# A change to a kernel

A Trainium2 kernel in raw Bass. Each change is traced through the code before it is run; then its result is given, and at the end why.

## The inputs

From the reference program:

~~~python
D_MODEL = 1024
BATCH = 1
SEQ = 256
DEPTH = 1
N_FOX_HEADS = 8
FOX_HEAD_DIM = 64
FOX_WIDTH = N_FOX_HEADS * FOX_HEAD_DIM
N_DIFF_HEADS = 4
DIFF_QK_DIM = 64
DIFF_V_DIM = 2 * DIFF_QK_DIM
DIFF_QK_WIDTH = N_DIFF_HEADS * 2 * DIFF_QK_DIM
DIFF_WIDTH = N_DIFF_HEADS * DIFF_V_DIM
MIX_WIDTH = FOX_WIDTH + DIFF_WIDTH
IN_SIZES = (FOX_WIDTH, FOX_WIDTH, FOX_WIDTH, N_FOX_HEADS,
            DIFF_QK_WIDTH, DIFF_QK_WIDTH, DIFF_WIDTH)
IN_WIDTH = sum(IN_SIZES)
IN_SPLITS = tuple(int(v) for v in np.cumsum(IN_SIZES)[:-1])
ROPE_THETA = 500000.0
ROPE_DIM = DIFF_QK_DIM // 4
D_FF = 2816
FFN_RESIDUAL_WEIGHT = 0.5
Q_BLOCK = 128
RMS_EPS = 1e-6
DEPTH_2 = 2
HEAD_DIM = 64
ROT_DIM = HEAD_DIM // 4
NORM_EPS = 1e-6
SB_HEADS = 4
NSA_HEADS = 8
NSA_GROUPS = 2
NSA_HPG = NSA_HEADS // NSA_GROUPS
NSA_CMP_LEN = 32
NSA_CMP_STRIDE = 16
NSA_CMP_HIDDEN = 2 * HEAD_DIM
NSA_SEL_LEN = 64
NSA_SEL_N = 16
NSA_WINDOW = 512
NSA_FORCED_SCORE = 1.0e4
DSA_HEADS = 4
DSA_IDX_HEADS = 8
def setup_inputs(seed=0):
    out = dict(first_inputs(seed))
    for name, value in second_inputs(seed + 1).items():
        if name != "x":
            out[name + "_2"] = value
    return out
def setup_inputs(seed=0):
    import zlib
    import numpy as np
    out = dict(_drawn_inputs(seed))
    spreads = {}
    factors = {'ffn1_post_g': 3.334,
     'mix_post_g': 3.116,
     'fox_forget_b': 8.0,
     'diff_lambda_q1': 8.0,
     'diff_subln_g': 3.782,
     'ffn2_pre_g': 4.312,
     'ffn2_post_g': 5.721,
     'ffn1_norm_2': 5.329,
     'mix_norm_2': 3.568,
     'nsa_q_norm_2': 8.0,
     'nsa_k_norm_2': 8.0,
     'nsa_cmp_pe_2': 3.966,
     'dsa_q_norm_2': 8.0,
     'dsa_k_norm_2': 8.0,
     'ffn2_norm_2': 6.838}
    for name, (base, spread) in spreads.items():
        noise = np.random.default_rng([zlib.crc32(name.encode()), seed]).standard_normal(out[name].shape)
        drawn = base * np.exp(spread * noise) if base else spread * noise
        out[name] = jnp.asarray(drawn.astype(out[name].dtype))
    for name, factor in factors.items():
        out[name] = (out[name] * factor).astype(out[name].dtype)
    return out
~~~

## The kernel

This version passes the check below. Parts that the changes do not touch are left out, as marked.

~~~python
from contextlib import ExitStack
import numpy as np
import concourse.bass as bass
from concourse import mybir
F32 = mybir.dt.float32
F32R = mybir.dt.float32r
BF16 = mybir.dt.bfloat16
ALU = mybir.AluOpType
ACT = mybir.ActivationFunctionType
AX = mybir.AxisListType
P = 128
S = 256
NT = S // P
D = 1024
KC = D // P
# ... lines 16 to 18 left out
UNIT = 2048
RAW_SLOTS = 3
W_SLOTS = 4
# ... lines 22 to 30 left out
        self.eng, self.sem, self.n = eng, sem, 0
# ... lines 32 to 36 left out
def const_arrays():
    j = np.arange(P)[:, None]
    t = np.arange(P)[None, :]
    cols = {}
# ... lines 41 to 46 left out
    cols["causal"] = np.concatenate([(t > j) * NEG, np.zeros((P, P)), (t > j) * NEG], axis=1)
# ... lines 48 to 51 left out
    pos = np.arange(S)
    for name, dim in (("16", 16), ("8", 8)):
        c, s = rope(pos, dim)
        for nm, v in (("cos", c), ("sin", s)):
            cols[nm + name] = v.reshape(NT, P, dim // 2).transpose(1, 0, 2).reshape(P, -1)
    nc_blocks = S // 16 - 1
    c, s = rope(np.arange(nc_blocks) * 16 + 31, 16)
    for nm, v in (("coscmp", c), ("sincmp", s)):
        full = np.zeros((P, 8))
        full[:2 * nc_blocks] = np.tile(v, (2, 1))
        cols[nm] = full
    end = np.arange(nc_blocks) * 16 + 31
    vis = (end[None, None, :] <= (np.arange(NT)[None, :, None] * P + np.arange(P)[:, None, None]))
    cols["cmpvis"] = (vis * 1.0).reshape(P, -1)
    cols["cmpbias"] = ((~vis) * NEG).reshape(P, -1)
# ... lines 67 to 69 left out
    cols["headdiag"] = bd
    place, at = {}, 0
    for name, v in cols.items():
# ... lines 73 to 75 left out
    table = np.concatenate([v for v in cols.values()] + [(j >= t) * NEG, fold], axis=1).astype(np.float32)
    return table, place
def build(nc, A, place, out):
    with ExitStack() as ctx:
        sems = {}
        def sem(name):
            if name not in sems:
                sems[name] = ctx.enter_context(nc.semaphore(name))
            return sems[name]
        def sb(name, shape, dt=F32):
            return ctx.enter_context(nc.sbuf_tensor(name, shape, dt))
        raw = [sb(f"raw{i}", [P, UNIT]) for i in range(RAW_SLOTS)]
        w_hi = [sb(f"w_hi{i}", [P, UNIT], F32R) for i in range(W_SLOTS)]
        w_lo = [sb(f"w_lo{i}", [P, UNIT], F32R) for i in range(W_SLOTS)]
        aT = sb("aT", [P, 2, KC, S], F32R)
        aT_hi, aT_lo = aT[:, 0], aT[:, 1]
        act_hi = [sb(f"act_hi{i}", [P, 2, S], F32R) for i in range(2)]
        act_lo = [sb(f"act_lo{i}", [P, 2, S], F32R) for i in range(2)]
        x = sb("x", [P, NT, D])
        tmp = sb("tmp", [P, 2176])
        qk_t = sb("qk_t", [P, 16, S])
        consts = sb("consts", [P, max(a + w for a, w in place.values())])
        cbf = sb("cbf", [P, 2 * P], BF16)
        gains = sb("gains", [P, NGAIN, KC])
# ... lines 100 to 102 left out
        oT_hi, oT_lo = (sb(f"oT_{i}", [P, 4, S], F32R) for i in ("hi", "lo"))
# ... lines 104 to 106 left out
        forget_hi, forget_lo = (sb(f"forget_{i}", [P, KC * 8], F32R) for i in ("hi", "lo"))
        ps = ctx.enter_context(nc.psum_tensor("ps", [P, 8, 512], F32))
# ... lines 109 to 111 left out
        gate_t, up_t = (tmp[:, c:c + 2 * S].rearrange("p (f s) -> p f s", f=2) for c in (2 * S, 4 * S))
        rstd_rows = p_buf[:, :, :, :].rearrange("p a b c -> p (a b c)")[:, D:D + S]
# ... lines 114 to 119 left out
        ident_bf = cbf[:, 0:P]
        notpast_bf = cbf[:, P:2 * P]
# ... lines 122 to 131 left out
        def tp(q):
            return ps[:, 4 + q, :].rearrange("p (c s) -> p c s", c=4)
        def tmp_quarter(q):
            return tmp[:, q * 512:(q + 1) * 512].rearrange("p (c s) -> p c s", c=4)
        def a_quarter(a, q):
            t, c = q // 2, 4 * (q % 2)
            return a[:, c:c + 4, t * P:(t + 1) * P]
        raw_loaded = [sem(f"raw_loaded{i}") for i in range(RAW_SLOTS)]
        hi_ready, lo_ready, unit_used = sem("hi_ready"), sem("lo_ready"), sem("unit_used")
        gu_t0_done, silu_ready, act_ready = sem("gu_t0_done"), sem("silu_ready"), sem("act_ready")
        act_t_done = sem("act_t_done")
        act_hi_ready, act_lo_ready = sem("act_hi_ready"), sem("act_lo_ready")
        gu_done, gu_summed, gate_scaled = sem("gu_done"), sem("gu_summed"), sem("gate_scaled")
        rstd_rows_done, rstd_rows_ready = sem("rstd_rows_done"), sem("rstd_rows_ready")
        ss_ready, rstd_ready, x_ready = sem("ss_ready"), sem("rstd_ready"), sem("x_ready")
        tp_done, tmp_ready = sem("tp_done"), sem("tmp_ready")
        half_ready, post_scaled = sem("half_ready"), sem("post_scaled")
        aT_hi_ready, aT_ready = sem("aT_hi_ready"), sem("aT_ready")
        edge_hi, edge_lo, edge_loaded, ident_loaded = (sem("edge_hi"), sem("edge_lo"), sem("edge_loaded"),
                                                       sem("ident_loaded"))
        first_loaded, const_loaded, gain_loaded, stored = (sem("first_loaded"), sem("const_loaded"),
                                                           sem("gain_loaded"), sem("stored"))
        x_loaded = [sem(f"x_loaded{t}") for t in range(NT)]
        phases = PLAN[FIRST_STAGE:STAGES]
        n_units = 0
        n_b = n_item = n_block = n_mix2 = 0
        n_t = n_post = steps = 0
        n_x = -2 * NT
        info = []
        for ph in phases:
            ph = dict(ph)
            ph["u0"], ph["t0"], ph["x0"], ph["s0"], ph["post0"] = n_units, n_t, n_x, steps, n_post
# ... lines 164 to 169 left out
            ph["index"] = len(info)
# ... lines 171 to 180 left out
        for prev, ph in zip([None] + info, info + [None]):
# ... lines 182 to 189 left out
        def load(sp, n, src, slot=None):
            k = n % RAW_SLOTS if slot is None else slot
            if slot is not None or n >= RAW_SLOTS:
                sp.wait_ge(lo_ready, n - (RAW_SLOTS - 1))
# ... lines 194 to 196 left out
            dst = raw[k][:, 0:width]
            if len(src.shape) == 3:
                dst = dst.rearrange("p (a b) -> p a b", a=src.shape[1])
            sp.dma_start(dst, src).then_inc(raw_loaded[k], 16)
        def split_hi(act, n, like=None, loads=None):
            k, w = (n if like is None else like) % RAW_SLOTS, (n if like is None else like) % W_SLOTS
            if like is None and n >= n_units:
                return
            act.wait_ge(raw_loaded[k], raw_count(n) if loads is None else 16 * loads)
            if like is not None or n >= W_SLOTS:
                act.wait_ge(unit_used, n - (W_SLOTS - 1))
            nc.scalar.activation(w_hi[w][:, :], raw[k][:, :], ACT.Copy).then_inc(hi_ready, 1)
        def split_lo(dve, n, like=None):
            k, w = (n if like is None else like) % RAW_SLOTS, (n if like is None else like) % W_SLOTS
            if like is None and n >= n_units:
                return
            dve.wait_ge(hi_ready, n + 1)
            nc.vector.tensor_tensor(w_lo[w][:, :], raw[k][:, :], w_hi[w][:, :].bitcast(F32), ALU.subtract)\
# ... lines 215 to 228 stand in the diff
        def column(c):
            return stats[:, c:c + 1]
        def rstd(ph, t):
            return column(ph["pre_c"][t])
        def rstd_scaled(ph, t):
            return column(32 + ph["pre_c"][t])
        def rstd_root(ph, t):
            return column(64 + 2 * ph["post0"] + t)
        def second_sum(ph, t):
            return column(70 + 2 * ph["post0"] + t)
        def wait_x(eng, ph, t, h):
            if ph["index"] == 0:
# ... lines 241 to 250 left out
        def pool_power(pool, chain, c, second):
            if second is None:
                chain(nc.gpsimd.tensor_scalar(column(c), column(c), EPS, None, ALU.add))
            else:
                chain(nc.gpsimd.tensor_scalar(column(c), column(c), second, EPS, ALU.add, ALU.add))
# ... lines 256 to 261 left out
        def pool_pre(pool, chain, ph, t):
            c = ph["pre_c"][t]
            pool.wait_ge(ss_ready, NT * ph["index"] + t + 1)
# ... lines 265 to 276 left out
                    pool_pre(pool, chain, ph, t)
        def wait_rstd(eng, ph, t):
            eng.wait_ge(rstd_ready, ph["pre_c"][t] + 1)
        def pe_transpose_quarter(pe, q, src):
            for c in range(4):
                k = 4 * (q % 2) + c
                last = nc.tensor.transpose(tp(q)[:, c, :], src[:, q // 2, k * P:(k + 1) * P], ident)
            last.then_inc(tp_done, 1)
        def pe_transpose_x(pe, ph, t):
# ... lines 286 to 306 stand in the diff
            else:
                eng.wait_ge(half_ready, 3 * ph["index"] + 2 * t + h + 1)
        def half(h):
            return slice(h * 512, (h + 1) * 512)
        def acc_half(t, h):
            return ps[:, 2 * t + h, :]
        def act_post(act, ph, t, h):
            c = ph["post_c"][t]
            scale = rstd_root(ph, t) if ph["kind"] == "ffn" else ROOT_D
# ... lines 316 to 318 left out
        def dve_residual(dve, ph, t):
            for h in range(2):
                wait_output(dve, ph, t, h)
                weight = rstd_scaled(ph, t) if ph["kind"] == "ffn" else ph["weight"]
                nc.vector.scalar_tensor_tensor(x[:, t, half(h)], acc_half(t, h), weight, x[:, t, half(h)],
                                               ALU.mult, ALU.add).then_inc(x_ready, 1)
        def dve_post_gain(dve, ph, t, h):
            dve.wait_ge(sem("post_squared"), 4 * ph["post0"] + 2 * t + h + 1)
            dst, gain = xn[:, t, half(h)], post_gain[:, half(h)]
            if ph["kind"] == "ffn":
                ins = nc.vector.scalar_tensor_tensor(dst, acc_half(t, h), rstd_scaled(ph, t), gain, ALU.mult, ALU.mult)
            else:
                ins = nc.vector.tensor_tensor(dst, acc_half(t, h), gain, ALU.mult)
            ins.then_inc(post_scaled, 1)
        def dve_post_residual(dve, ph, t):
            dve.wait_ge(rstd_ready, ph["post_c"][t] + 1)
            for h in range(2):
                dve.wait_ge(post_scaled, 4 * ph["post0"] + 2 * t + h + 1)
                nc.vector.scalar_tensor_tensor(x[:, t, half(h)], xn[:, t, half(h)], column(ph["post_c"][t]),
# ... lines 338 to 360 stand in the diff
            posts = prev["post"]
            if posts:
                act_post(act, prev, 0, 0)
                act_post(act, prev, 0, 1)
            if ph is None:
                return
            if posts:
                act_post(act, prev, 1, 0)
            act_transposed(act, ph["t0"], 0)
            if posts:
                act_post(act, prev, 1, 1)
            split_hi(act, prev["u_end"] + 2)
            act_prenorm(act, ph, 0)
            act_transposed(act, ph["t0"], 1)
            split_hi(act, prev["u_end"] + 3)
            act_prenorm(act, ph, 1)
        def dve_boundary(dve, prev, ph):
# ... lines 378 to 384 left out
            if ph:
                if prev["kind"] == "mix2":
                    split_lo(dve, prev["u_end"])
                    split_lo(dve, prev["u_end"] + 1)
                dve_transposed(dve, ph["t0"], 0, ph["gain"])
                dve_aT_lo(dve, ph["t0"], 0)
# ... lines 391 to 394 left out
            else:
                dve_residual(dve, prev, 1)
            if ph:
                if not prev["post"]:
                    split_lo(dve, prev["u_end"] + 2)
                dve_transposed(dve, ph["t0"], 1, ph["gain"])
                dve_aT_lo(dve, ph["t0"], 1)
                if prev["post"]:
# ... lines 403 to 427 stand in the diff
                    load(sp, 3 * s + (u0 + d), w[bass.ds(3 * s + d, 1)].rearrange("a p f -> p (a f)"),
                         slot=(u0 + d) % RAW_SLOTS)
            load(sp, u0 + 3 * STEPS - 1, w[3 * STEPS - 1])
# ... lines 431 to 445 stand in the diff
                nc.tensor.matmul(dst, aT_hi[:, a, toks], lo[:, k, :], start=False, stop=False)
                if not late:
                    last = nc.tensor.matmul(dst, aT_lo[:, a, toks], hi[:, k, :], start=False, stop=a == KC - 1)
            if late:
                pe.wait_ge(aT_ready, q)
                for k in range(KC // 2):
                    last = nc.tensor.matmul(dst, aT_lo[:, k, toks], hi[:, k, :], start=False, stop=False)
            return last
        def pe_gate_up(pe, ph, s, like, between=None):
# ... lines 455 to 457 left out
            for kh in range(2):
                d = kh - 1
                pe.wait_ge(lo_ready, 3 * s + (u0 + d + 1))
                slot = (3 * like + u0 + d) % W_SLOTS
                hi, lo = (w.rearrange("p (k f) -> p k f", k=KC // 2) for w in (w_hi[slot][:, :], w_lo[slot][:, :]))
                for j, c in enumerate((0, STEP_F, P, STEP_F + P)):
                    dst = gu_bank(like, j)
                    for k in range(KC // 2):
                        a = kh * (KC // 2) + k
                        nc.tensor.matmul(dst, hi[:, k, c:c + P], aT[:, :, a, :], start=a == 0, stop=a == KC - 1,
                                         skip_group_check=True)
                    for k in range(KC // 2):
                        a = kh * (KC // 2) + k
                        mm = nc.tensor.matmul(dst[:, 0, :], lo[:, k, c:c + P], aT_hi[:, a, :], start=False,
                                              stop=a == KC - 1, skip_group_check=True)
                    if kh == 1 and j < 3:
                        mm.then_inc(gu_done, 1)
                mm.then_inc(unit_used, 1)
                if kh == 0 and between:
                    between()
        def wait_block(eng, ph, s, j):
            if j < 3:
                eng.wait_ge(gu_done, 3 * s + (3 * ph["n0"] + j + 1))
            else:
                eng.wait_ge(unit_used, 3 * s + (ph["u0"] + 1))
# ... lines 483 to 487 left out
        def pe_rstd_rows(pe, ph):
            for t in range(NT):
                wait_rstd(pe, ph, t)
                last = nc.tensor.transpose(ps[:, RSTD_BANK, t * P:(t + 1) * P],
                                           rstd(ph, t).broadcast_to([P, P]), ident)
            last.then_inc(rstd_rows_done, 1)
        def pe_rows(pe, n, slot, hi_a, lo_a, banks, first, last, tiles=(0, 1), between=None, halves=None):
            pe.wait_ge(lo_ready, n + 1)
            hi, lo = (w.rearrange("p (c n) -> p c n", c=2) for w in (w_hi[slot][:, :], w_lo[slot][:, :]))
            for t in tiles:
                toks = slice(t * P, (t + 1) * P)
                for h in range(2):
                    if h == 1 and between is not None:
                        between()
                    dst = ps[:, banks + 2 * t + h, :]
                    cols = slice(h * 512, (h + 1) * 512)
                    for c in range(2):
                        nc.tensor.matmul(dst, hi_a[:, c, toks], hi[:, c, cols], start=first and c == 0, stop=False)
                        nc.tensor.matmul(dst, hi_a[:, c, toks], lo[:, c, cols], start=False, stop=False)
                        mm = nc.tensor.matmul(dst, lo_a[:, c, toks], hi[:, c, cols], start=False,
                                              stop=last and c == 1)
                    if halves is not None and (t, h) != (NT - 1, 1):
                        mm.then_inc(halves, 1)
            return mm
        def pe_down(pe, ph, s, like, first=False):
# ... lines 513 to 516 left out
            for t in range(NT):
                if first and t == 1:
                    pe.wait_ge(gu_summed, 4 * (ph["n0"] + 1) + 2)
                mm = pe_rows(pe, n, (3 * like + ph["u0"] + 1) % W_SLOTS, act_hi[par], act_lo[par], 0, first, False, (t,))
            mm.then_inc(unit_used, 1)
        def next_of(ph):
            return info[ph["index"] + 1] if ph["index"] + 1 < len(info) else None
        def pe_last_rows(pe, ph, parts, first=False, before=(), ffn_end=None, inside=None):
            count, after = len(parts), next_of(ph)
            n = ph["u_end"] - count
            def transpose_next():
                if after:
                    pe_transpose_x(pe, after, 0)
            for t in range(NT):
                for i, (hi_a, lo_a) in enumerate(parts):
# ... lines 532 to 544 left out
                    mm = pe_rows(pe, n + i, (n + i) % W_SLOTS, hi_a, lo_a, 0, first and i == 0, final, (t,), between,
                                 half_ready if final else None)
                    if t == 1:
                        mm.then_inc(unit_used, 1)
        def pe_ffn(pe, ph):
            u0, s0, last = ph["u0"], ph["s0"], STEPS - 1
            def part(kh, t, between=None):
                mm = pe_gate_up_part(pe, ph, t, kh, between)
                if t == 1:
# ... lines 554 to 560 stand in the diff
                pe_rstd_rows(pe, ph)
            pe_gate_up(pe, ph, 1, 1, between=first_acts)
            pe_down(pe, ph, 1, 1, first=True)
            with pe.Fori(2, last, 4) as s:
                for j in range(4):
                    pe_gate_up(pe, ph, s + j, 2 + j)
                    pe_down(pe, ph, s + j, 2 + j)
            pe_gate_up(pe, ph, last, last)
            def before_first():
# ... lines 570 to 574 left out
        def act_step(act, ph, s, like, in_loop=False, last=False):
            u0, s0, par = ph["u0"], ph["s0"], like % 2
            def split(d):
                n = 3 * s + (u0 + d)
                if in_loop:
                    turn = (u0 + d - (u0 + d) % RAW_SLOTS) // RAW_SLOTS
                    split_hi(act, n, like=3 * like + u0 + d, loads=s + turn + 1)
                else:
                    split_hi(act, n)
            if not in_loop and s == 0:
                wait_rstd(act, ph, 0)
                act.wait_ge(gu_t0_done, ph["ffn_before"] + 1)
                for t in range(NT):
                    if t:
                        act.wait_ge(unit_used, u0 + 2)
# ... lines 590 to 595 left out
            def hi(f):
                act.wait_ge(act_ready, 2 * s + (2 * s0 + f + 1))
                nc.scalar.activation(act_hi[par][:, f, :], up_t[:, f, :], ACT.Copy).then_inc(act_hi_ready, 1)
            split(1)
            if like == 1:
                for t in range(NT):
                    act.wait_ge(act_t_done, 2 * ph["ffn_before"] + t + 1)
                    nc.scalar.activation(act_hi[0][:, :, t * P:(t + 1) * P], act_t_psum(t), ACT.Copy)\
                        .then_inc(act_hi_ready, 1)
                act.wait_ge(rstd_rows_done, ph["ffn_before"] + 1)
                nc.scalar.activation(rstd_rows, ps[:, RSTD_BANK, 0:S], ACT.Copy).then_inc(rstd_rows_ready, 1)
# ... lines 607 to 609 left out
            hi(0)
            silu(1)
            hi(1)
            if last:
                split_hi(act, ph["u_end"] + 1)
        def dve_step(dve, ph, s, like, in_loop=False, last=False):
            u0, s0, par = ph["u0"], ph["s0"], like % 2
            def split(d):
                n = 3 * s + (u0 + d)
                if in_loop:
                    split_lo(dve, n, like=3 * like + u0 + d)
                else:
                    split_lo(dve, n)
# ... lines 623 to 627 left out
            def summed(dst, f, j):
                wait_block(dve, ph, s, j)
                bank = gu_bank(like, j)
                nc.vector.tensor_reduce(dst[:, f, :], bank.rearrange("p w s -> p s w"), AX.X, ALU.add)\
# ... lines 632 to 640 left out
            def lo(f):
                dve.wait_ge(act_hi_ready, 2 * s + (2 * s0 + f + 1))
                nc.vector.tensor_tensor(act_lo[par][:, f, :], up_t[:, f, :], act_hi[par][:, f, :].bitcast(F32),
                                        ALU.subtract).then_inc(act_lo_ready, 1)
            split(1)
            if like == 1:
                for t in range(NT):
                    dve.wait_ge(act_hi_ready, 2 * s0 + t + 1)
                    toks = slice(t * P, (t + 1) * P)
                    nc.vector.tensor_tensor(act_lo[0][:, :, toks], act_t_psum(t), act_hi[0][:, :, toks].bitcast(F32),
                                            ALU.subtract).then_inc(act_lo_ready, 1)
# ... lines 652 to 661 left out
            lo(0)
# ... lines 663 to 667 left out
        def run_steps(eng, ph, step, after_second=None):
# ... lines 669 to 693 left out
        def pe_quarter(pe, ph, blocks, b, t, h, between=None):
            first, _, w = blocks[b]
# ... lines 696 to 698 left out
            pe.wait_ge(lo_ready, n + 1)
            hi, lo = (a[n % W_SLOTS][:, :].rearrange("p (k f) -> p k f", f=w) for a in (w_hi, w_lo))
# ... lines 701 to 708 left out
            if t == 1 and (w == 512 or h == 1):
                last.then_inc(unit_used, 1)
            if t == 0 and h == 1:
                last.then_inc(proj_t0, 1)
        def pe_tile(pe, ph, blocks, b, t, between=None):
            for h in range(2):
                pe_quarter(pe, ph, blocks, b, t, h, between)
        def pe_enter_mixer(pe, ph):
            def part(kh, t, between=None):
                mm = pe_gate_up_part(pe, ph, t, kh, between, bank=0)
                if t == 1:
                    mm.then_inc(unit_used, 1)
                elif kh == 1:
                    mm.then_inc(proj_t0, 1)
# ... lines 723 to 725 left out
        def act_evac(act, ph, blocks, b, t, pieces):
            first, _, w = blocks[b]
            if t == 0:
                act.wait_ge(proj_t0, ph["block0"] + b + 1)
            else:
                act.wait_ge(unit_used, ph["u0"] + first + w // 256)
# ... lines 732 to 751 left out
        def evac_items(eng, st, items, parity, bank=0):
            for i, (srcs, dst, scale) in enumerate(items):
# ... lines 754 to 759 left out
                if parity == 0:
                    nc.scalar.activation(dst, src, ACT.Copy, scale=scale).then_inc(item_act, 1)
# ... lines 762 to 819 left out
        def evac_pt(eng, att, b, hh):
# ... lines 821 to 825 left out
            if hh == 0:
                nc.scalar.activation(dst, src, ACT.Copy).then_inc(att_pt_act, 1)
# ... lines 828 to 856 left out
        def act_o_hi(act, att, c):
            att["closed"](act, c)
            nc.scalar.activation(att["o"](c)[0], o_psum(c), ACT.Copy).then_inc(o_hi_ready, 1)
        def dve_o_lo(dve, att, c):
            dve.wait_ge(o_hi_ready, att["C0"] + c + 1)
            hi, lo = att["o"](c)
            nc.vector.tensor_tensor(lo, o_psum(c), hi.bitcast(F32), ALU.subtract).then_inc(o_lo_ready, 1)
# ... lines 864 to 898 left out
        def rope(dve, chain, view, n, half, cos, sin, scratch, ready):
# ... lines 900 to 912 left out
            nc.vector.tensor_tensor(x2, e, f, ALU.add).then_inc(ready, 1)
# ... lines 914 to 972 left out
        def dif_mix_of(dve, chain, b):
# ... lines 974 to 988 left out
            for t in range(NT):
                nc.vector.scalar_tensor_tensor(p1[:, key_cols[t]], p1[:, key_cols[t]], row_inv[:, 2 * t:2 * t + 1],
                                               p2[:, key_cols[t]], ALU.mult, ALU.add).then_inc(dif_mixed, 1)
# ... lines 992 to 999 left out
        def dif_evac_pt(act, b):
# ... lines 1001 to 1003 left out
            nc.scalar.activation(pt_buf[:, b % 2, 0, :], ps[:, PT_BANK, 0:3 * P], ACT.Copy).then_inc(dif_pt_ready, 1)
# ... lines 1005 to 1014 left out
        def dif_finish(act, b):
# ... lines 1016 to 1021 left out
            nc.scalar.activation(diff_nat[:, :, b * DV:(b + 1) * DV], dif_psum, ACT.Copy).then_inc(dif_out, 1)
        def dve_sub_norm(dve, half):
# ... lines 1024 to 1026 left out
            nc.vector.tensor_tensor(heads, heads, diff_ss[:, :, 2 * half:2 * half + 2].unsqueeze(3)
                                    .broadcast_to([P, NT, 2, DV]), ALU.mult).then_inc(sem("subln_ready"), 1)
# ... lines 1029 to 1043 left out
        def dve_sub_lo(dve, half):
            dve.wait_ge(sem("sub_hi_ready"), half + 1)
            nc.vector.scalar_tensor_tensor(aT_lo[:, 4 + 2 * half:6 + 2 * half, :], sub_t_psum(half), sub_gain,
                                           aT_hi[:, 4 + 2 * half:6 + 2 * half, :].bitcast(F32), ALU.mult,
                                           ALU.subtract).then_inc(sem("sub_lo_ready"), 1)
# ... lines 1049 to 1051 left out
        def pe_forget(pe):
            pe.wait_ge(sem("forget_split"), 1)
            hi, lo = (w[:, :].rearrange("p (k f) -> p k f", k=KC) for w in (forget_hi, forget_lo))
# ... lines 1055 to 1067 left out
        def act_forget_copy(act):
            act.wait_ge(sem("forget_done"), 1)
            nc.scalar.activation(forget_sb, ps[0:FH, FORGET_BANK, 0:S], ACT.Copy).then_inc(sem("forget_copied"), 1)
# ... lines 1071 to 1082 left out
        def pool_mix1_loads(pool):
# ... lines 1084 to 1087 left out
            pool.dma_start(forget_b, A["fox_forget_b"][0].partition_broadcast(P)).then_inc(sem("mix1_loaded"), 16)
# ... lines 1089 to 1091 left out
            pool.dma_start(sub_gain, A["diff_subln_g"].rearrange("a d -> d a")).then_inc(sem("mix1_loaded"), 16)
# ... lines 1093 to 1100 left out
        def pe_mix1(pe, ph):
# ... lines 1102 to 1143 left out
            for i in range(DH + 2):
# ... lines 1145 to 1150 left out
                elif i < 5:
# ... lines 1152 to 1154 left out
                    mm = rows(i // 2 - 1, i % 2, first=i < 4)
                    if i == 3:
                        mm.then_inc(unit_used, 1)
# ... lines 1158 to 1164 left out
            rows(1, 1, between=inside).then_inc(unit_used, 1)
# ... lines 1166 to 1168 left out
            rows(2, 1, between=lambda: pe_sub_transposes(pe, 1)).then_inc(unit_used, 1)
            pe.wait_ge(sem("sub_lo_ready"), 2)
            rows(3, 0, last=True, halves=half_ready)
            rows(3, 1, last=True, between=lambda: pe_transpose_x(pe, next_of(ph), 0), halves=half_ready)\
                .then_inc(unit_used, 1)
        def act_mix1(act, chain, ph):
# ... lines 1175 to 1178 left out
            nc.scalar.activation(forget_hi[:, :], forget_w, ACT.Copy).then_inc(sem("forget_hi_ready"), 1)
# ... lines 1180 to 1234 left out
        def dve_mix1(dve, chain, ph):
# ... lines 1236 to 1252 left out
            nc.vector.tensor_reduce(lam_sum, lam_prod, AX.X, ALU.add).then_inc(sem("lam_sum_ready"), 1)
# ... lines 1254 to 1259 left out
            nc.vector.tensor_tensor(logf_lo, log_f, logf_hi.bitcast(F32), ALU.subtract).then_inc(sem("logf_ready"), 1)
# ... lines 1261 to 1267 left out
            for c, w in ((0, P), (P, S)):
                nc.vector.scalar_tensor_tensor(decay[:, :, c:c + w], c_psum[:, :, 0:w], -1.0,
                                               const("causal")[:, c:c + w].unsqueeze(1).broadcast_to([P, FH, w]),
                                               ALU.mult, ALU.add).then_inc(sem("decay_ready"), 1)
# ... lines 1272 to 1348 left out
        SIDE_BANK, CMP_BANK = 2, 3
        def ev(name, ph):
            return sem(name), ph["mix2_before"] + 1
        def wait(eng, name, ph, times=1):
# ... lines 1353 to 1358 left out
        def attentions(ph):
# ... lines 1360 to 1382 left out
            def o(c):
                hi, lo = o_chunks(1 + c // 2)
# ... lines 1385 to 1419 left out
        def act_merged_hi(act, ph, t):
            for q in (2 * t, 2 * t + 1):
                act.wait_ge(sem("merged_t_done"), 4 * ph["mix2_before"] + q + 1)
                nc.scalar.activation(a_quarter(aT_hi, q), tp(q), ACT.Copy).then_inc(sem("merged_hi_ready"), 1)
# ... lines 1424 to 1428 left out
        def wait_branch(eng, ph, br, t, h):
            if (t, h) == (NT - 1, 1):
                eng.wait_ge(unit_used, ph["u0"] + (24, 26, 27)[br])
# ... lines 1432 to 1458 left out
        def pe_sb_logw(pe, half, ph):
            sp_ = sb_view(ptb, half)
            for h in (2 * half, 2 * half + 1):
                dst, own = sb_bank(h), sp_[:, h % 2, :]
                def add(c0, c1, a, b):
                    return nc.tensor.matmul(dst[:, c0:c1], a, b, start=False, stop=True, skip_group_check=True)
# ... lines 1465 to 1490 left out
        def pool_mix2_loads(pool, ph):
            l = ph["l"]
            loaded = ev("mix2_loaded", ph)[0]
            for a in range(2):
# ... lines 1495 to 1497 left out
                pool.dma_start(cmp_w2[:, a, :], A["nsa_cmp_w2_2"][l, a]).then_inc(loaded, 16)
                pool.dma_start(cmp_pe[:, a, :], A["cmp_pe"][l, a]).then_inc(loaded, 16)
# ... lines 1500 to 1502 left out
            pool.dma_start(cmp_gain, A["nsa_k_norm_2"][l, 0].partition_broadcast(P)).then_inc(loaded, 16)
            n_const = consts.shape[1]
            pool.dma_start(cmp_fold, A["const_table"][:, n_const + P:n_const + P + 32]).then_inc(loaded, 16)
# ... lines 1506 to 1523 left out
        def pe_mix2(pe, ph):
# ... lines 1525 to 1537 left out
            def hidden():
                for i in range(4 * KC):
                    a, j = i // 16, i % 16
                    rows_ = slice(32 * (j % 4), 32 * (j % 4) + 32)
                    mm = nc.tensor.matmul(ps[rows_, CMP_BANK, a * P:(a + 1) * P], cmp_in[:, a, j, :],
                                          cmp_w1[:, a, j, :], start=j < 4, stop=j >= 12, tile_position=(0, 32 * (j % 4)))
                mm.then_inc(ev("hidden_parts", ph)[0], 1)
            def fold():
                wait(pe, "hidden_copied", ph)
                for a in range(2):
                    mm = nc.tensor.matmul(ps[:, CMP_BANK, 2 * P + 32 * a:2 * P + 32 * (a + 1)],
                                          cmp_parts[:, a * P:(a + 1) * P], cmp_fold, start=True, stop=True)
                mm.then_inc(ev("hidden_ready", ph)[0], 1)
# ... lines 1551 to 1629 left out
            def branch(n, bank, first, last, t, rows_of=None):
                mm = pe_rows(pe, u0 + n, (u0 + n) % W_SLOTS, *o_chunks(n - 23), bank, first, last, (t,),
                             halves=rows_of and sem(rows_of))
                if t == 1:
                    mm.then_inc(unit_used, 1)
# ... lines 1635 to 1670 left out
        def act_mix2(act, chain, ph):
# ... lines 1672 to 1719 left out
            nc.scalar.activation(cmp_parts, ps[:, CMP_BANK, 0:2 * P], ACT.Copy).then_inc(ev("hidden_copied", ph)[0], 1)
# ... lines 1721 to 1751 left out
            for hh in range(2):
                c = slice(hh * NB, (hh + 1) * NB)
                nc.scalar.activation(half_rows(kc_t, hh)[:, c], half_rows(ps[:, CMP_BANK, 256:256 + 2 * NB], hh)[:, c],
                                     ACT.Copy).then_inc(ev("kcT_ready", ph)[0], 1)
# ... lines 1756 to 1797 left out
        def dve_mix2(dve, chain, ph):
# ... lines 1799 to 1832 left out
            def qk_sums(i, part):
                _, _, h0, n = part
# ... lines 1835 to 1838 left out
                nc.vector.tensor_scalar(ss, ss, 1.0 / HD, EPS, ALU.mult, ALU.add).then_inc(sem("qk_ss_ready"), 1)
# ... lines 1840 to 1902 left out
            nc.vector.tensor_copy(vc_in.rearrange("p (r x) -> p r x", r=NH // NG), cmp_hid[:, 1, :].unsqueeze(1)
                                  .broadcast_to([P, NH // NG, NG * NB])).then_inc(ev("hid_ready", ph)[0], 1)
# ... lines 1905 to 1944 left out
            nc.vector.tensor_tensor(kc[:, 0:8], kc_rot[:, 0:8], kc_rot[:, 8:16], ALU.subtract)
            nc.vector.tensor_tensor(kc[:, 8:16], kc_rot[:, 16:24], kc_rot[:, 24:32], ALU.add)\
# ... lines 1947 to 1957 left out
            nc.vector.tensor_copy(dk_twice.rearrange("p t (r d) -> p t r d", r=2), qk_nat[:, :, NH + DSH, :].unsqueeze(2)
                                  .broadcast_to([P, NT, 2, HD])).then_inc(ev("dk_ready", ph)[0], 1)
# ... lines 1960 to 1965 left out
            chain(nc.vector.tensor_scalar(nsa_gate, nsa_gate, 1.0, None, ALU.add))
# ... lines 1967 to 1970 left out
            vis = const("cmpvis").rearrange("p (t c) -> p t c", t=NT).unsqueeze(2).broadcast_to(shape)
            bias = const("cmpbias").rearrange("p (t c) -> p t c", t=NT).unsqueeze(2).broadcast_to(shape)
            def cmp_shift():
                wait(dve, "cmp_scores", ph)
                sc = ps[:, CMP_BANK, 0:NT * NH * NB].rearrange("p (t h c) -> p t h c", t=NT, h=NH)
                chain(nc.vector.tensor_tensor(cmp_s, sc, bias, ALU.add))
# ... lines 1977 to 1979 left out
                nc.vector.tensor_tensor(cmp_s, cmp_s, cmp_max.unsqueeze(3).broadcast_to(shape), ALU.subtract)\
                    .then_inc(ev("cmp_shifted", ph)[0], 1)
            def cmp_softmax():
# ... lines 1983 to 1985 left out
                chain(nc.vector.tensor_reduce(cmp_den, cmp_s, AX.X, ALU.add))
# ... lines 1987 to 1989 left out
                chain(nc.vector.tensor_tensor(cmp_den, cmp_den, cmp_zero, ALU.add))
# ... lines 1991 to 1995 left out
                nc.vector.tensor_tensor(cmp_s, cmp_s, cmp_den.unsqueeze(3).broadcast_to(shape), ALU.mult)\
# ... lines 1997 to 2034 left out
            ahead(28)
            dve_merged_lo(dve, ph, 1)
        block = ctx.enter_context(nc.Block())
        @block.sync
        def _(sp):
            first_unit = A["ffn_units"][0][0]
            sp.dma_start(x[:, 0, half(0)], A["x"][0, 0:P, half(0)]).then_inc(sem("x_half_loaded"), 16)
            sp.dma_start(x[:, 0, half(1)], A["x"][0, 0:P, half(1)]).then_inc(x_loaded[0], 16)
# ... lines 2043 to 2048 stand in the diff
                elif ph["kind"] == "mix1":
                    sp_mix1(sp, ph)
                else:
                    sp_mix2(sp, ph)
            for t in range(NT):
                for h in range(2):
                    sp.wait_ge(x_ready, n_x + 2 * t + h + 1)
                    sp.dma_start(out[0, t * P:(t + 1) * P, half(h)], x[:, t, half(h)]).then_inc(stored, 16)
            sp.wait_ge(stored, 16 * 2 * NT)
        @block.gpsimd
        def _(pool):
# ... lines 2060 to 2063 left out
            pool.wait_ge(hi_ready, 2)
            pool.dma_start(consts[:, P:n_const], A["const_table"][:, P:n_const]).then_inc(const_loaded, 16)
            pool.dma_start(notpast, A["const_table"][:, n_const:n_const + P]).then_inc(const_loaded, 16)
            for prev, ph in zip([None] + info, info + [None]):
                pool_boundary(pool, chain, prev, ph)
                if ph is None:
                    break
                if ph["post"]:
                    if ph["post0"] > 0:
                        wait_x(pool, ph, 1, 1)
                    pool.dma_start(post_gain, A[ph["post"]][0].partition_broadcast(P))\
                        .then_inc(gain_loaded, 16)
                after = next_of(ph)
                if after and after["kind"] == "mix1":
                    pool_mix1_loads(pool)
                if after and after["kind"] == "mix2":
                    pool_mix2_loads(pool, after)
                if ph["kind"] == "mix1":
                    pool_mix1(pool, chain, ph)
                if ph["kind"] == "mix2":
# ... lines 2084 to 2090 stand in the diff
                    pe.wait_ge(sem("masks_ready"), 1)
                if ph["kind"] == "ffn":
                    pe_ffn(pe, ph)
                elif ph["kind"] == "mix1":
                    pe_mix1(pe, ph)
                else:
                    pe_mix2(pe, ph)
        @block.scalar
        def _(act):
            act.dma_start(ident, A["const_table"][:, 0:P]).then_inc(ident_loaded, 16)
            act.dma_start(gains[:, :, :], A["gains"]).then_inc(first_loaded, 16)
            chain = Chain(act, sem("act_chain"))
            for prev, ph in zip([None] + info, info + [None]):
                if prev is None:
# ... lines 2105 to 2107 left out
                if ph is None:
# ... lines 2109 to 2116 left out
        def _(dve):
# ... lines 2118 to 2122 left out
            for prev, ph in zip([None] + info, info + [None]):
                if prev is None:
# ... lines 2125 to 2127 left out
                if ph is None:
                    break
                if ph["kind"] == "ffn":
                    run_steps(dve, ph, dve_step, masks if prev is None else None)
# ... lines 2132 to 2136 left out
PLAN = [
    {**FFN, "l": 0, "ffn": 0, "post": "ffn1_post_g", "gain": 0},
    {"kind": "mix1", "l": 0, "gain": 1, "post": "mix_post_g", "weight": 1.0},
    {**FFN, "l": 0, "ffn": 1, "post": "ffn2_post_g", "gain": 2},
]
GAINS = [("ffn1_pre_g", 0), ("mix_pre_g", 0), ("ffn2_pre_g", 0)]
for _l in range(2):
    PLAN += [
        {**FFN, "l": _l, "ffn": 2 + 2 * _l, "gain": 3 + 3 * _l},
        {"kind": "mix2", "l": _l, "gain": 4 + 3 * _l, "post": None, "weight": 1.0},
        {**FFN, "l": _l, "ffn": 3 + 2 * _l, "gain": 5 + 3 * _l},
    ]
    GAINS += [("ffn1_norm_2", _l), ("mix_norm_2", _l), ("ffn2_norm_2", _l)]
NGAIN = len(GAINS)
UNITS1 = 16
UNITS2 = 31
def pack_ffn(gate, up, down):
    gu = np.stack([gate, up]).reshape(2, 2, KC // 2, P, STEPS, STEP_F).transpose(4, 1, 3, 2, 0, 5)
    gu = gu.reshape(2 * STEPS, P, UNIT)
    dn = down.reshape(STEPS, 2, P, D).transpose(0, 2, 1, 3).reshape(STEPS, P, UNIT)
# ... lines 2157 to 2160 left out
def kernel(**inputs):
# ... lines 2162 to 2166 left out
    ffn_units = []
    for i in (1, 2):
        ffn_units.append(pack_ffn(arrays.pop(f"ffn{i}_w_gate")[0], arrays.pop(f"ffn{i}_w_up")[0],
                                  arrays.pop(f"ffn{i}_w_down")[0]))
    both, down = ([arrays.pop(f"ffn{i}_w_{k}_2") for i in (1, 2)] for k in ("gu", "down"))
    for l in range(2):
        for i in range(2):
            ffn_units.append(pack_ffn(both[i][l, :, :DFF], both[i][l, :, DFF:], down[i][l]))
    arrays["ffn_units"] = np.stack(ffn_units)
# ... lines 2176 to 2178 left out
    cols = np.arange(arrays["w_in_2"].shape[2])
    cols[768:1280] = 768 + head_order(HD)
    cols[2048:2072] = 2048 + head_order(3)
    arrays["w_in_2"] = np.ascontiguousarray(arrays["w_in_2"][:, :, cols])
    arrays["w_br_b_2"] = np.ascontiguousarray(arrays["w_br_b_2"][:, head_order(HD), :])
    arrays["gains"] = np.ascontiguousarray(
        np.stack([arrays[name][l].reshape(KC, P) for name, l in GAINS]).transpose(2, 0, 1))
# ... lines 2186 to 2188 left out
    A = {k: nc.dram_tensor("in_" + k, v.shape, mybir.dt.from_np(v.dtype), kind="ExternalInput").ap()
         for k, v in arrays.items()}
    out = nc.dram_tensor("out_0", (1, S, D), F32, kind="ExternalOutput").ap()
    build(nc, A, place, out)
    r = run_bass_kernel_spmd(nc, [{"in_" + k: v for k, v in arrays.items()}], core_ids=[0])
    return r.results[0]["out_0"]
~~~

## The check

Each version is built for the chip and then run in the instruction-level simulator with its race detector on. The run must end, and the outputs must be finite and agree with the reference within bounds. A version can fail by a data race, a semaphore race, a deadlock, NaN or inf, wrong values, a read of memory that it has not written, or a refusal by the build. The simulator fills memory that was never written with NaN and refuses most reads of bytes that still belong to an earlier tile. The race detector takes semaphore waits and drains, with what follows from them, as order. Queue order serves between TensorE's matmuls and transposes, except in the row-tile case below; on another engine it does not order a compute instruction's write after an earlier compute instruction's read, whatever the distance. It also counts as data races, when nothing orders them, two engines on one PSUM bank and 32-partition quadrant, reads included; two matmuls from different row tiles of one tiling mode into one bank and quadrant; and two Pool instructions in which different Q7 cores both read or both write the same 16 partitions, the cores being counted from each operand's start partition. A wait on an engine's compute instruction covers its earlier compute instructions. Most reads of SBUF or PSUM bytes last written under another tensor's name are refused, padding included.

## Change 1, to the kernel above

~~~diff
--- before.py
+++ after.py
@@ -215,14 +215,17 @@
                 .then_inc(lo_ready, 1)
         def first_half(h):
             return slice(h * UNIT // 2, (h + 1) * UNIT // 2)
-        def split_first_hi(act, h):
-            act.wait_ge(raw_loaded[0] if h else edge_loaded, 16)
-            nc.scalar.activation(w_hi[0][:, first_half(h)], raw[0][:, first_half(h)], ACT.Copy)\
+        def split_first_hi(act, n, h):
+            if h:
+                act.wait_ge(raw_loaded[n], 16)
+            else:
+                act.wait_ge(edge_loaded, 16 * (n + 1))
+            nc.scalar.activation(w_hi[n][:, first_half(h)], raw[n][:, first_half(h)], ACT.Copy)\
                 .then_inc(hi_ready if h else edge_hi, 1)
-        def split_first_lo(dve, h):
-            dve.wait_ge(hi_ready if h else edge_hi, 1)
+        def split_first_lo(dve, n, h):
+            dve.wait_ge(hi_ready if h else edge_hi, n + 1)
             cols = first_half(h)
-            nc.vector.tensor_tensor(w_lo[0][:, cols], raw[0][:, cols], w_hi[0][:, cols].bitcast(F32), ALU.subtract)\
+            nc.vector.tensor_tensor(w_lo[n][:, cols], raw[n][:, cols], w_hi[n][:, cols].bitcast(F32), ALU.subtract)\
                 .then_inc(lo_ready if h else edge_lo, 1)
         sq_out = [buf[:, :, :, :].rearrange("p a b c -> p (a b c)")[:, 0:D] for buf in (p_buf, pt_buf)]
         ROOT_D = 1.0 / 32.0
@@ -286,21 +289,27 @@
             for h in range(2):
                 wait_x(pe, ph, t, h)
                 pe_transpose_quarter(pe, 2 * t + h, x)
+        def dve_gained(dve, inst, q, gain):
+            dve.wait_ge(tp_done, 4 * inst + q + 1)
+            c = 4 * (q % 2)
+            nc.vector.tensor_tensor(tmp_quarter(q), tp(q), gains[:, gain, c:c + 4].unsqueeze(2)
+                                    .broadcast_to([P, 4, P]), ALU.mult).then_inc(tmp_ready, 1)
         def dve_transposed(dve, inst, t, gain):
             for q in (2 * t, 2 * t + 1):
-                dve.wait_ge(tp_done, 4 * inst + q + 1)
-                c = 4 * (q % 2)
-                nc.vector.tensor_tensor(tmp_quarter(q), tp(q), gains[:, gain, c:c + 4].unsqueeze(2)
-                                        .broadcast_to([P, 4, P]), ALU.mult).then_inc(tmp_ready, 1)
+                dve_gained(dve, inst, q, gain)
+        def dve_quarter_lo(dve, inst, q):
+            dve.wait_ge(aT_hi_ready, 4 * inst + q + 1)
+            nc.vector.tensor_tensor(a_quarter(aT_lo, q), tmp_quarter(q), a_quarter(aT_hi, q).bitcast(F32),
+                                    ALU.subtract).then_inc(aT_ready, 1)
         def dve_aT_lo(dve, inst, t):
             for q in (2 * t, 2 * t + 1):
-                dve.wait_ge(aT_hi_ready, 4 * inst + q + 1)
-                nc.vector.tensor_tensor(a_quarter(aT_lo, q), tmp_quarter(q), a_quarter(aT_hi, q).bitcast(F32),
-                                        ALU.subtract).then_inc(aT_ready, 1)
+                dve_quarter_lo(dve, inst, q)
+        def act_quarter_hi(act, inst, q):
+            act.wait_ge(tmp_ready, 4 * inst + q + 1)
+            nc.scalar.activation(a_quarter(aT_hi, q), tmp_quarter(q), ACT.Copy).then_inc(aT_hi_ready, 1)
         def act_transposed(act, inst, t):
             for q in (2 * t, 2 * t + 1):
-                act.wait_ge(tmp_ready, 4 * inst + q + 1)
-                nc.scalar.activation(a_quarter(aT_hi, q), tmp_quarter(q), ACT.Copy).then_inc(aT_hi_ready, 1)
+                act_quarter_hi(act, inst, q)
         def wait_output(eng, ph, t, h):
             if (t, h) == (NT - 1, 1):
                 eng.wait_ge(unit_used, ph["u_end"])
@@ -338,23 +347,29 @@
                                                x[:, t, half(h)], ALU.mult, ALU.add).then_inc(x_ready, 1)
         def act_begin(act, ph):
             act_transposed(act, ph["t0"], 0)
-            for h in range(2):
-                split_first_hi(act, h)
-            act_transposed(act, ph["t0"], 1)
+            split_first_hi(act, 0, 0)
+            split_first_hi(act, 0, 1)
+            act_quarter_hi(act, ph["t0"], 2)
+            split_first_hi(act, 1, 0)
             act_prenorm(act, ph, 0)
-            split_hi(act, 1)
+            act_quarter_hi(act, ph["t0"], 3)
+            split_first_hi(act, 1, 1)
+            split_hi(act, 2)
             act_prenorm(act, ph, 1)
-            split_hi(act, 2)
             split_hi(act, 3)
         def dve_begin(dve, ph):
+            nc.vector.memset(cbf[:, :], 0.0).then_inc(sem("warm_ready"), 1)
             dve.wait_ge(first_loaded, 16)
             dve_transposed(dve, ph["t0"], 0, ph["gain"])
             dve_aT_lo(dve, ph["t0"], 0)
-            split_first_lo(dve, 0)
-            dve_transposed(dve, ph["t0"], 1, ph["gain"])
-            split_first_lo(dve, 1)
-            dve_aT_lo(dve, ph["t0"], 1)
-            split_lo(dve, 1)
+            split_first_lo(dve, 0, 0)
+            dve_gained(dve, ph["t0"], 2, ph["gain"])
+            split_first_lo(dve, 0, 1)
+            dve_quarter_lo(dve, ph["t0"], 2)
+            dve_gained(dve, ph["t0"], 3, ph["gain"])
+            split_first_lo(dve, 1, 0)
+            dve_quarter_lo(dve, ph["t0"], 3)
+            split_first_lo(dve, 1, 1)
             split_lo(dve, 2)
             split_lo(dve, 3)
         def act_boundary(act, prev, ph):
@@ -403,25 +418,56 @@
                     split_lo(dve, prev["u_end"] + 2)
                 split_lo(dve, prev["u_end"] + 3)
         def pe_enter(pe, ph, part):
-            if ph["index"] == 0:
-                pe_transpose_x(pe, ph, 0)
-                pe_transpose_x(pe, ph, 1)
-                part(0, 0)
-                part(0, 1)
-                part(1, 0)
-                part(1, 1)
-            else:
-                part(0, 0)
-                part(1, 0, lambda: pe_transpose_x(pe, ph, 1))
-                part(0, 1)
-                part(1, 1)
-        def pe_edge_waits(pe, ph, n, i, t):
-            if ph["index"] == 0 and i == 0 and t == 0:
-                return lambda: pe.wait_ge(edge_lo, 1), lambda: pe.wait_ge(lo_ready, 1)
-            return lambda: pe.wait_ge(lo_ready, n + 1), None
+            part(0, 0)
+            part(1, 0, lambda: pe_transpose_x(pe, ph, 1))
+            part(0, 1)
+            part(1, 1)
+        def pe_warm(pe, n):
+            for _ in range(n):
+                nc.tensor.matmul(ps[:, 7, 0:S], cbf[:, 0:P], cbf[:, 0:S], start=True, stop=True)
+        def pe_begin(pe, ph):
+            pe.wait_ge(sem("warm_ready"), 1)
+            pe_warm(pe, 14)
+            pe.wait_ge(ident_loaded, 16)
+            pe_transpose_x(pe, ph, 0)
+            pe_warm(pe, 12)
+            pe_transpose_x(pe, ph, 1)
+            halves = ((0, 1), (2, 3))
+            def unit(kh):
+                hi, lo = (w[kh][:, :].rearrange("p (k f) -> p k f", k=KC // 2) for w in (w_hi, w_lo))
+                def add(t, a, w, ks):
+                    for k in ks:
+                        c = kh * (KC // 2) + k
+                        mm = nc.tensor.matmul(ps[:, 4 + t, :], a[:, c, t * P:(t + 1) * P], w[:, k, :],
+                                              start=c == 0 and w is hi and a is aT_hi, stop=c == KC - 1 and w is lo)
+                    return mm
+                pe.wait_ge(aT_hi_ready, kh + 1)
+                pe.wait_ge(edge_hi, kh + 1)
+                add(0, aT_hi, hi, halves[0])
+                pe.wait_ge(aT_ready, kh + 1)
+                add(0, aT_lo, hi, halves[0])
+                pe.wait_ge(edge_lo, kh + 1)
+                add(0, aT_hi, lo, halves[0])
+                pe.wait_ge(hi_ready, kh + 1)
+                add(0, aT_hi, hi, halves[1])
+                add(0, aT_lo, hi, halves[1])
+                pe.wait_ge(aT_hi_ready, 2 + kh + 1)
+                add(1, aT_hi, hi, halves[0])
+                add(1, aT_hi, hi, halves[1])
+                add(1, aT_hi, lo, halves[0])
+                pe.wait_ge(lo_ready, kh + 1)
+                mm = add(0, aT_hi, lo, halves[1])
+                if kh == 1:
+                    mm.then_inc(gu_t0_done, 1)
+                pe.wait_ge(aT_ready, 2 + kh + 1)
+                add(1, aT_lo, hi, halves[0])
+                add(1, aT_lo, hi, halves[1])
+                add(1, aT_hi, lo, halves[1]).then_inc(unit_used, 1)
+            unit(0)
+            unit(1)
         def sp_ffn(sp, ph):
             w, u0 = A["ffn_units"][ph["ffn"]], ph["u0"]
-            for i in range(1 if u0 == 0 else 0, 5 if u0 == 0 else 2):
+            for i in range(2 if u0 == 0 else 0, 5 if u0 == 0 else 2):
                 load(sp, u0 + i, w[i])
             with sp.Fori(2 if u0 == 0 else 1, STEPS) as s:
                 for d in (-1, 0, 1):
@@ -431,15 +477,12 @@
         def pe_gate_up_part(pe, ph, t, kh, between=None, bank=4):
             n, late = ph["u0"] + kh, kh == 0
             q = 4 * ph["t0"] + 2 * t + kh + 1
-            waits = pe_edge_waits(pe, ph, n, kh, t)
             hi, lo = (w.rearrange("p (k f) -> p k f", k=KC // 2) for w in (w_hi[n % W_SLOTS][:, :], w_lo[n % W_SLOTS][:, :]))
             dst, toks = ps[:, bank + t, :], slice(t * P, (t + 1) * P)
             pe.wait_ge(aT_hi_ready if late else aT_ready, q)
-            waits[0]()
+            pe.wait_ge(lo_ready, n + 1)
             for k in range(KC // 2):
                 a = kh * (KC // 2) + k
-                if k == KC // 4 and waits[1]:
-                    waits[1]()
                 if k == KC // 4 and between:
                     between()
                 nc.tensor.matmul(dst, aT_hi[:, a, toks], hi[:, k, :], start=a == 0, stop=False)
@@ -554,7 +597,10 @@
                     mm.then_inc(unit_used, 1)
                 elif kh == 1:
                     mm.then_inc(gu_t0_done, 1)
-            pe_enter(pe, ph, part)
+            if ph["index"] == 0:
+                pe_begin(pe, ph)
+            else:
+                pe_enter(pe, ph, part)
             def first_acts():
                 for t in range(NT):
                     pe_act_transposes(pe, ph, t)
@@ -2043,6 +2089,9 @@
             sp.dma_start(raw[0][:, 0:UNIT // 2], first_unit[:, 0:UNIT // 2]).then_inc(edge_loaded, 16)
             sp.dma_start(x[:, 1, :], A["x"][0, P:2 * P, :]).then_inc(x_loaded[1], 16)
             sp.dma_start(raw[0][:, UNIT // 2:UNIT], first_unit[:, UNIT // 2:UNIT]).then_inc(raw_loaded[0], 16)
+            second_unit = A["ffn_units"][0][1]
+            sp.dma_start(raw[1][:, 0:UNIT // 2], second_unit[:, 0:UNIT // 2]).then_inc(edge_loaded, 16)
+            sp.dma_start(raw[1][:, UNIT // 2:UNIT], second_unit[:, UNIT // 2:UNIT]).then_inc(raw_loaded[1], 16)
             for ph in info:
                 if ph["kind"] == "ffn":
                     sp_ffn(sp, ph)
@@ -2084,7 +2133,6 @@
                     pool_mix2(pool, chain, ph)
         @block.tensor
         def _(pe):
-            pe.wait_ge(ident_loaded, 16)
             for ph in info:
                 if ph["kind"] != "ffn":
                     pe.wait_ge(const_loaded, 16 * 2)
~~~

### Trace

1. The diff in its own order.
- `split_first_hi/lo` take a unit `n`: `raw[n]`, `w_hi[n]`, `w_lo[n]`; semaphores `edge_loaded` (now to 32), `raw_loaded[n]`, `edge_hi`, `edge_lo`, `hi_ready`, `lo_ready`.
- Quarter helpers `dve_gained`, `dve_quarter_lo`, `act_quarter_hi` are factored out: `tmp`, `aT`, `tp_done`, `tmp_ready`, `aT_hi_ready`, `aT_ready`.
- `act_begin` and `dve_begin` are reordered; unit 1 is split in halves; a memset of `cbf` raises `warm_ready`.
- `pe_enter` loses its first-phase branch, and `pe_edge_waits` goes.
- `pe_warm` writes bank 7; `pe_begin` writes banks 4 and 5 after the transposes.
- `sp_ffn` starts its loads at unit 2; `pe_gate_up_part` waits plainly.
- `pe_ffn` selects `pe_begin` for index 0.
- The sync block adds two DMAs into `raw[1]`, on `edge_loaded` and `raw_loaded[1]`.
- The `ident_loaded` wait moves from the block's start into `pe_begin`.

2. Warm matmuls. `nc.vector.memset(cbf[:, :], 0.0).then_inc(sem("warm_ready"), 1)` is followed by `pe.wait_ge(sem("warm_ready"), 1)`, so the 256 bf16 columns are written under their own name before PE reads them. The operands are 128x128 and 128x256 bf16, the output is 256 fp32 in one bank, all legal. Does bank 7 meet another engine? Its other early user is `tp(3)`, written by PE in queue order after the second warm group, and DVE reads it only after `tp_done` 4. No warm matmul comes after that. Closed. The later mask writes into `cbf` are in left-out lines; the printed `run_steps(dve, ph, dve_step, masks ...)` puts the hook after early steps, whose DVE work waits on later PE increments, which cover the warm reads.

3. Transposes. PE waits `ident_loaded` 16 and then, per half, `wait_x`. Quarters 0 to 3 go to banks 4, 5, 6 and 7 and raise `tp_done` to 1, 2, 3, 4. The 12 warm matmuls between them write bank 7 while DVE may read banks 4 and 5, which are different banks.

4. Banks 4 and 5 are reused as accumulators. Can the first gate-up matmul hit bank 4 while DVE reads `tp(0)`? `pe.wait_ge(aT_hi_ready, kh + 1)` with kh=0 needs 1; ACT raised it after `tmp_ready` 1, which DVE raised on finishing its read of bank 4. For t=1, bank 5, the wait is `2 + kh + 1` = 3, after `tmp_ready` 3, which covers quarter 1. Ordered both times.

5. Accumulation. For t=0, kh=0, k=0: c=0 with `w is hi and a is aT_hi`, so start is true; everywhere else it is false. Each token tile gets hi·hi, lo·hi and hi·lo over k = 0..3 for both units, 12 matmuls per unit. For kh=1 the last t=0 matmul is c=7 with `lo`, stop true, and raises `gu_t0_done` once; the t=1 one ends likewise and raises `unit_used`. Across units `unit_used` gets 2 and `gu_t0_done` 1, as `part` gave. By the Trainium skill's PSUM page, the `first_mm` in one bank clears only that bank's bits, so banks 4 and 5 do not disturb each other.

6. Operand waits in `unit(kh)`. `edge_hi` kh+1 covers hi columns 0..1023, thus k=0,1 of width 512. `hi_ready` kh+1 covers k=2,3. `edge_lo` and `lo_ready` do the same for lo. `aT_ready` kh+1 covers quarter kh, and 2+kh+1 covers quarter 2+kh. DVE finishes q0, q1, q2, q3 in that order, so the counts mean what they say.

7. Deadlock. ACT: q0, q1, unit 0 halves, q2, half (1,0), prenorm 0, q3, half (1,1), unit 2. DVE: q0, q1 gained, lo 0 and 1, half (0,0), gained q2, half (0,1), lo q2, gained q3, half (1,0), lo q3, half (1,1). ACT q2 needs `tmp_ready` 3, behind only `edge_hi` 1; DVE lo q2 needs `aT_hi_ready` 3, already behind ACT's q2; ACT q3 needs `tmp_ready` 4, which follows. ACT's unit 3 needs `unit_used` from `n - (W_SLOTS - 1)`, which is skipped for n=3 since 3 < 4. No cycle appears.

8. Loads. `load` for n=2 has no wait; n=3 waits `lo_ready` 1, which DVE raises after half (0,1), and the earlier half (0,0) is covered as the same engine's earlier instruction. n=4 reuses `raw[1]` at `lo_ready` 2, after half (1,1), likewise covering half (1,0). Slot 1 still gets one 16 on `raw_loaded[1]` for unit 1, as `load` gave, so later counts hold.

9. The new DMAs. The sync queue issues
`sp.dma_start(raw[0][:, 0:UNIT // 2], ...).then_inc(edge_loaded, 16)`, then x tile 1, then the upper half of `raw[0]`, then
`sp.dma_start(raw[1][:, 0:UNIT // 2], ...).then_inc(edge_loaded, 16)`.
No `sp.wait_ge` stands between them. Both increments of `edge_loaded` can be outstanding at once.

10. Who waits on it? ACT for n=0: `act.wait_ge(edge_loaded, 16 * (n + 1))`, i.e. 16; for n=1, 32. Can 16 be reached without the first DMA complete? The Trainium skill's DMA page says that a DMA's increment arrives as separate +1 posts from up to 16 engines, that completion is not FIFO per issuing engine, and that when two in-flight DMAs share a semaphore, a wait for 16 can pass before the first has fully landed. Example: 15 engines finish the first and one slow engine does not; an engine that is ahead posts its +1 for the second; the total is 16 while some partitions of `raw[0][:, 0:1024]` are unwritten.

11. Does any other order save it? The wait for 16 is ACT's; the second DMA's issue does not depend on it. `load` gates later slots with `lo_ready`, but these DMAs do not go through `load`. Sharing one queue is no substitute by the same page. Nor do the two DMAs between them help, since they sit on other semaphores nobody waits on before the issue. Before the change `edge_loaded` had only one increment. The wait for 32 is sound, being the total. The fault stands for the wait at 16.

12. Other shared semaphores: `raw_loaded[0]` and `raw_loaded[1]` each have one outstanding increment; the next for slot 0 follows `lo_ready` 1 and so the wait for the upper half. `x_half_loaded` and `x_loaded[0]` are separate for the two halves of x. Only `edge_loaded` is at fault.

13. Weighing. Numerics, PSUM banks and waits of the PE part all close. The wait `edge_loaded` ≥ 16, which increments of two unordered DMAs can meet, exists on every schedule, since no line orders the second issue after that wait. The unordered read of `raw[0]` is its consequence, but the semaphore itself is the first thing a checker would name. The forecast is a semaphore race.

Verdict before the run: it fails with a semaphore race (chance of passing: 6 in 100).

### Result

The version failed with a semaphore race.

~~~text
SemaphoreRace: Activation (I-8651) waits for semaphore $128 edge_loaded >= 16, which can be met by SP (I-54) (incremented it to 16) and also by SP (I-57) (incremented it to 32): on hardware the wait may pass after either.
~~~

## Trying a fix

Steps 9 to 11 found this fault: I-8651 is the wait for `edge_loaded` at 16, I-54 and I-57 are the two `raw` lower-half loads. The second load needs its own semaphore; ordering its issue behind the wait would delay the early load.

~~~diff
--- before.py
+++ after.py
@@ -220,5 +220,5 @@
                 act.wait_ge(raw_loaded[n], 16)
             else:
-                act.wait_ge(edge_loaded, 16 * (n + 1))
+                act.wait_ge(sem("edge1_loaded") if n else edge_loaded, 16)
             nc.scalar.activation(w_hi[n][:, first_half(h)], raw[n][:, first_half(h)], ACT.Copy)\
                 .then_inc(hi_ready if h else edge_hi, 1)
@@ -2091,5 +2091,5 @@
             sp.dma_start(raw[0][:, UNIT // 2:UNIT], first_unit[:, UNIT // 2:UNIT]).then_inc(raw_loaded[0], 16)
             second_unit = A["ffn_units"][0][1]
-            sp.dma_start(raw[1][:, 0:UNIT // 2], second_unit[:, 0:UNIT // 2]).then_inc(edge_loaded, 16)
+            sp.dma_start(raw[1][:, 0:UNIT // 2], second_unit[:, 0:UNIT // 2]).then_inc(sem("edge1_loaded"), 16)
             sp.dma_start(raw[1][:, UNIT // 2:UNIT], second_unit[:, UNIT // 2:UNIT]).then_inc(raw_loaded[1], 16)
             for ph in info:
~~~

Each lower-half load now raises its own semaphore to 16 once, so each wait counts exactly one transfer. The later loads into slots 0 and 1 still follow `lo_ready` 1 and 2. One more semaphore is taken, and the total in use is not printed. A second fault hidden by the first, perhaps around the warm matmuls or the reordered splits, remains possible, but the counts traced there close. Chance of passing: 86 in 100.

The patched version passed the check.

The run confirms that the wait for unit 0 now counts one transfer, with no second fault found by the checker; the patched version was not run on a chip. The patch cures the fault: each lower half raises its own semaphore, and the early load, the half splits and the warm matmuls all stay. It adds no wait and costs only one more semaphore.

## Why change 1 failed

The rule that decides the case is on the Trainium skill's DMA page: each SDMA engine that a DMA uses posts its own +1, so a wait can pass early when two DMAs in flight share a semaphore. The page reports stale partitions observed on trn2, so a chip would be exposed too (not run).

The trace in hindsight. The forecast was right, and steps 9 to 11 decided it.

Two steps are partly false. Step 5 says that start is true for t=0, kh=0, k=0 and false everywhere else. The expression `c == 0 and w is hi and a is aT_hi` does not name t, so start is also true for t=1, kh=0, k=0, the first matmul into bank 5. That is what opens the second accumulation group, and the step's conclusion stands.

The other is step 7, "behind only `edge_hi` 1". Before it raises `tmp_ready` 3, DVE also waits for `first_loaded`, `tp_done` 1 to 3 and `aT_hi_ready` 1 and 2. None of these depends on ACT's q2, so no cycle follows.

Step 2 rested on left-out lines for the mask write into `cbf`, step 3 for `wait_x`, step 7 for `act_prenorm`, and step 8 for `raw_count`. The patched version keeps the warm matmuls, banks 4 and 5 and the interleaved order, and it passed, which settles those doubts for the checker.

To carry over. When a change adds a second DMA to an existing semaphore, check that its issue is ordered after every wait for the first DMA's count, or after the first DMA's full completion count by a wait on any engine that the issue follows. If both can be in flight, a wait for 16 does not prove that the first one landed, even when both are on one queue.
